# A change to a kernel

A Trainium2 kernel in Tile for eight cores. Each change is traced through the code before it is run; then its result is given, and at the end why.

## The inputs

From the reference program:

~~~python
D_MODEL = 1024
BATCH = 1
SEQ = 512
DEPTH = 2
CHUNK = 64
EPS = 1e-6
N_A_LAYERS = DEPTH // 2
N_B_LAYERS = DEPTH - N_A_LAYERS
SSM_EXPAND = 2
D_INNER = SSM_EXPAND * D_MODEL
SSM_HEAD_DIM = 64
N_SSM_HEADS = D_INNER // SSM_HEAD_DIM
N_SSM_GROUPS = 8
HEADS_PER_GROUP = N_SSM_HEADS // N_SSM_GROUPS
D_STATE = 128
SSM_CONV = 4
D_CONV_CH = D_INNER + 2 * N_SSM_GROUPS * D_STATE
D_IN_PROJ = D_INNER + D_CONV_CH + N_SSM_HEADS
ATT_HEAD_DIM = 64
N_Q_HEADS = D_MODEL // ATT_HEAD_DIM
N_KV_HEADS = 4
Q_PER_KV = N_Q_HEADS // N_KV_HEADS
Q_DIM = N_Q_HEADS * ATT_HEAD_DIM
KV_DIM = N_KV_HEADS * ATT_HEAD_DIM
WINDOW = 128
WINDOW_CHUNKS = WINDOW // CHUNK
D_FF = 2816
FFN_CONV = 3
kernel_name = "yoco_mamba2_swa_sink_convffn"
~~~

The reference program's inputs, by name, type and shape, before any split over the cores:

~~~text
x: bfloat16 [1, 512, 1024]
a_norm_pre: bfloat16 [1, 1024]
a_in_proj: bfloat16 [1, 1024, 6176]
a_conv_w: bfloat16 [1, 4, 4096]
a_conv_b: bfloat16 [1, 4096]
a_dt_bias: bfloat16 [1, 32]
a_a_log: bfloat16 [1, 32]
a_d_skip: bfloat16 [1, 32]
a_gate_norm: bfloat16 [1, 2048]
a_out_proj: bfloat16 [1, 2048, 1024]
a_norm_post: bfloat16 [1, 1024]
kv_norm: bfloat16 [1024]
w_kv: bfloat16 [1024, 512]
b_kv: bfloat16 [512]
b_norm_pre: bfloat16 [1, 1024]
w_q: bfloat16 [1, 1024, 1024]
b_q: bfloat16 [1, 1024]
sinks: bfloat16 [1, 16]
w_o: bfloat16 [1, 1024, 1024]
b_o: bfloat16 [1, 1024]
b_norm_post: bfloat16 [1, 1024]
f_norm_pre: bfloat16 [2, 1024]
f_up: bfloat16 [2, 1024, 5632]
f_conv_w: bfloat16 [2, 3, 5632]
f_conv_b: bfloat16 [2, 5632]
f_down: bfloat16 [2, 2816, 1024]
f_norm_post: bfloat16 [2, 1024]
~~~

## The kernel

This version passes the check below. Parts that the changes do not touch are left out, as marked.

~~~python
from concourse import mybir
import concourse.bass as bass
AX = ("core_a", "core_b", "hbm")
ACT = mybir.ActivationFunctionType
ALU = mybir.AluOpType
BF = mybir.dt.bfloat16
F32 = mybir.dt.float32
LN2 = 0.6931471805599453
def input_shard_spec():
    return {
        "a_out_proj": (None, AX, None),
        "f_down": (None, AX, None),
        "w_q": (None, None, AX),
        "b_q": (None, AX),
        "w_o": (None, AX, None),
        "sinks": (None, AX),
        "a_dt_bias": (None, AX),
        "a_a_log": (None, AX),
        "a_d_skip": (None, AX),
        "a_gate_norm": (None, AX),
    }
class Tl:
    def __init__(self, make, shape, dt, tag, bufs, psum):
        self.make, self.shape, self.dt, self.tag, self.bufs, self.psum = make, list(shape), dt, tag, bufs, psum
        self.real, self.hist, self.ops, self.no, self.bank = None, [], [], 0, None
    def get(self):
        if self.real is None:
            self.real = self.make()
        return self.real
    def __getitem__(self, idx):
        return Vw(self, [], [(0, n) for n in self.shape])[idx]
class Vw:
    def __init__(self, tile, chain, reg):
        self.tile, self.chain, self.reg = tile, chain, reg
    def _n(self, m, *a, **k):
        return Vw(self.tile, self.chain + [(m, a, k)], self.reg)
# ... lines 37 to 49 left out
    def rearrange(self, *a, **k):
        return self._n("rearrange", *a, **k)
    def unsqueeze(self, *a):
        return self._n("unsqueeze", *a)
    def to_broadcast(self, *a):
        return self._n("to_broadcast", *a)
    def mat(self):
        x = self.tile.get()
        for m, a, k in self.chain:
            x = getattr(x, m)(*a, **k)
        return x
    def free(self):
        n = 1
        for lo, hi in self.reg[1:]:
            n *= hi - lo
        return n
    def inner(self):
        return len(self.chain) > 1 and self.chain[-1][0] == "to_broadcast" and self.chain[-2][1] == (2,)
    def small(self):
        return self.tile.dt == BF and not self.tile.psum
def hit(a, b):
    return all(x[0] < y[1] and y[0] < x[1] for x, y in zip(a, b))
def covers(a, b):
    return all(x[0] <= y[0] and y[1] <= x[1] for x, y in zip(a, b))
class Op:
    __slots__ = ("alts", "deps", "i", "start", "end", "inst", "first", "need", "eng", "after", "lat", "nd", "succ", "bank", "ord", "pr")
class Sched:
    def __init__(self, real):
        self.real, self.ops, self.rot, self.late = real, [], {}, 0
    def tile(self, t):
        if t.tag is not None:
            ring = self.rot.setdefault(t.tag, [])
            t.no = len(ring)
            ring.append(t)
    def add(self, alts, writes, reads, after=(), lat=0):
        o = Op()
        o.pr = len(self.ops) + self.late
        o.alts, o.i, o.after, o.lat, o.inst = alts, len(self.ops), list(after), lat, None
        o.first, o.need, o.succ, o.bank, o.ord = [], [], [], None, []
        deps = {d: 1 for d in o.after}
        for v, w in [(r, False) for r in reads] + [(x, True) for x in writes]:
            t = v.tile
            if not t.ops and t.tag is not None:
                o.first.append(t)
            elif t.tag is not None and t.ops[0] is not o:
                o.ord.append(t.ops[0])
            t.ops.append(o)
            vreg = [(0, n) for n in t.shape] if t.psum else v.reg
            for reg, d, dw in t.hist:
                if (dw or w) and d is not o and hit(reg, vreg):
                    deps[d] = 1
            if w:
                t.hist = [h for h in t.hist if not covers(vreg, h[0]) or h[1] is o]
            t.hist.append((vreg, o, w))
        o.deps = list(deps)
        self.ops.append(o)
        return o
    def gap(self, d, o, e):
        if d.eng == e:
            return 0 if e == "pe" else (120 if e != "sp" else 0)
        if d.eng == "pe" or e == "pe":
            return 200
        return 130
    def run(self):
        ops = self.ops
        firsts = {}
        for t_ops in ops:
            for t in t_ops.first:
                ring = self.rot[t.tag]
                if t.no > 0:
                    p = ring[t.no - 1].ops
                    if p and p[0] is not t_ops:
                        t_ops.ord.append(p[0])
                if t.no >= t.bufs:
                    t_ops.need.extend(x for x in ring[t.no - t.bufs].ops if x is not t_ops)
        for o in ops:
            al = {d: 1 for d in o.deps}
            al.update({d: 1 for d in o.need + o.ord})
            o.nd = len(al)
            for d in al:
                d.succ.append(o)
        free = {"pe": 0, "act": 0, "dve": 0, "pool": 0, "sp": 0, "dma": 0}
        cand = [o for o in ops if o.nd == 0]
        for o in ops:
            o.eng = None
        order, opened, queue = [], set(), []
        while cand:
            best = None
            for o in cand:
                if o.bank and o.bank[1] and o.bank[0] in opened:
                    continue
                ch = None
                for e, c, f in o.alts:
                    r = free[e]
                    for d in o.deps:
                        r = max(r, d.end + self.gap(d, o, e))
                    for d in o.need:
                        r = max(r, d.end + self.gap(d, o, e))
                    for d in o.ord:
                        r = max(r, d.start)
                    if e == "sp" and len(queue) >= 8:
                        r = max(r, queue[-8])
                    if ch is None or r + c < ch[0] + ch[2]:
                        ch = (r, e, c, f)
                k = (ch[0], o.pr)
                if best is None or k < best[0]:
                    best = (k, o, ch)
            _, o, (r, e, c, f) = best
            if o.bank:
                (opened.discard if o.bank[2] else opened.add)(o.bank[0])
            o.eng, o.start = e, r
            free[e] = r + c
            o.end = r + c
            if o.lat:
                s = max(free["dma"], r + c + (700 if e == "pool" else 1500))
                free["dma"] = s + o.lat
                o.end = s + o.lat + 700
                if e == "sp":
                    queue.append(o.end)
            order.append((o, f))
            cand.remove(o)
            for x in o.succ:
                x.nd -= 1
                if x.nd == 0:
                    cand.append(x)
        if len(order) != len(ops):
            raise RuntimeError("the operations wait for each other")
        return order
def mat(x):
    if isinstance(x, Vw):
        return x.mat()
    return x
class Eng:
    def __init__(self, S, name):
        self._S, self._name = S, name
    def __getattr__(self, m):
        def call(*a, **k):
            o = self._S.add([self._alt(m, a, k)], *self._rw(m, a, k))
            if self._name == "pe" and a[0].tile.tag != "ps_y":
                t = a[0].tile
                tr = m == "transpose"
                o.bank = (t.bank or id(t), tr or k["start"], tr or k["stop"])
        return call
    def _rw(self, m, a, k):
        w, r = [], []
        for i, x in enumerate(a):
            if isinstance(x, Vw):
                (w if i == 0 else r).append(x)
        for n, x in k.items():
            if isinstance(x, Vw):
                (w if n in ("out", "accum_out") else r).append(x)
        if m == "matmul" and not k.get("start"):
            r.append(a[0])
        return w, r
    def _alt(self, m, a, k):
# ... lines 205 to 217 left out
        elif e == "dve":
# ... lines 219 to 221 left out
            elif m == "tensor_reduce":
                c = 70 + 1.04 * r[0].free()
            elif m == "reciprocal":
                c = 70 + 6.3 * n
            else:
                c = 70 + (0.52 if allbf else 1.04) * n
                if m == "tensor_scalar":
                    c += 55
        else:
            c = 90 + (0.95 if m in ("tensor_copy", "memset") else 2.1) * n
        real = self._S.real[e]
        def emit():
            return getattr(real, m)(*[mat(x) for x in a], **{q: mat(x) for q, x in k.items()})
        return e, c, emit
def kernel(tc, ins, outs):
# ... lines 237 to 239 left out
    NB = 2
    TB = 512 // NB
    OW = TB // 8
    NCH = TB // 128
    NQC = TB // 64
    GROUP = [list(range(8))]
    W3 = (128, 128, 96)
    SC = 2.0 ** -64
    EPS = 1e-6
    S = Sched({"pe": nc.tensor, "act": nc.scalar, "dve": nc.vector, "pool": nc.gpsimd, "sp": nc.sync})
    vec, act, pe, pool_e = Eng(S, "dve"), Eng(S, "act"), Eng(S, "pe"), Eng(S, "pool")
    ENG = {"dve": vec, "act": act, "pool": pool_e}
    def either(m, *a, engs=("dve", "pool"), **k):
        S.add([ENG[e]._alt(m, a, k) for e in engs], *vec._rw(m, a, k))
    def cp(o, i, engs=("act", "dve")):
        alts = [ENG[e]._alt("activation", (o, i, ACT.Copy), {}) if e == "act" else ENG[e]._alt("tensor_copy", (o, i), {})
                for e in engs]
        S.add(alts, [o], [i])
    es = ExitStack()
    with es:
        pp = es.enter_context(tc.sbuf_pool(name="pers", bufs=1))
        wk = es.enter_context(tc.sbuf_pool(name="work", bufs=2))
        ps = es.enter_context(tc.psum_pool(name="ps", bufs=1))
        def T(name, shape, dt=BF):
            t = Tl(None, shape, dt, None, 1, False)
            t.real = pp.tile(list(shape), dt, name=name)
            return t
        def Wt(tag, shape, dt=BF, bufs=2):
            t = Tl(lambda: wk.tile(list(shape), dt, name=tag, tag=tag, bufs=bufs), shape, dt, tag, bufs, False)
            S.tile(t)
            return t
        def P(tag, shape, dt=F32):
            tag = {"pj": "aux", "nrm": "aux", "cp": "ch", "cr": "ch"}.get(tag, tag)
            bufs = {"mm": 3, "aux": 3, "y": 1, "ch": 1}[tag]
            t = Tl(lambda: ps.tile(list(shape), dt, name=tag, tag=tag, bufs=bufs), shape, dt, "ps_" + tag, bufs, True)
            S.tile(t)
            return t
        nc.scalar.preload_act_table_set("natural_log_exp_and_others")
        pid = nc.sync.partition_id()
        kvh = pid // 2
        def ld(dst, src, after=(), eng="sp"):
            shp = 1
            for lo, hi in dst.reg:
                shp *= hi - lo
            holder = []
            def emit():
                inst = S.real[eng].dma_start(out=dst.mat(), in_=src)
                for g in after:
                    tc.add_manual_dep(inst.ins, g.inst.ins.name, mybir.DependencyInfo(
                        mybir.DependencyClass.Sync, mybir.DependencyReason.DATA), reason="keep the DMA queues free")
                return inst
            return S.add([(eng, 360 if eng == "sp" else 100, emit)], [dst], [], after=after, lat=shp * 2 / 340 + 20)
        xtp = [Wt("sb", [128, 2, 1024]) for _ in range(2)]
        prm = T("prm", [128, 128])
# ... lines 294 to 299 left out
        def ldin(off, width, dst):
            ld(win[:, :, dst:dst + width], ip[:, bass.ds(pid * width + off, width)].rearrange("(k p) c -> p k c", p=128))
# ... lines 302 to 345 left out
        ag = [[T(f"ag{s}_{b}", [128, 2, 8, 4, OW]) for b in range(NB)] for s in range(2)] * 2
        rs = [[T(f"rs{s}_{b}", [128, 2, 8, 4 * OW]) for b in range(NB)] for s in range(2)] * 2
        fin = rs[2]
        a0 = [T(f"a0_{b}", [128, 8, TB]) for b in range(NB)]
        g0 = T("g0", [128, 8], F32)
        pt = P("aux", [128, 128], BF)
        pe.transpose(pt[:, 0:8], prm[0:8, :], ident[0:8, 0:8])
        vec.tensor_copy(g0[:], pt[:, 0:8])
        def xnorm(i):
            x = xtp[i // 2][:, i % 2, :]
            junk = Wt("junk", [128, 1024], bufs=2)
            ss = T(f"xss{i}", [128, 1], F32)
            a1 = (junk[:], x, ACT.Square), dict(accum_out=ss[:])
            a2 = (junk[:], x, 1.0, x), dict(op0=ALU.mult, op1=ALU.mult, accum_out=ss[:])
            S.add([act._alt("activation", *a1), vec._alt("scalar_tensor_tensor", *a2)], *act._rw("activation", *a1))
            act.activation(ss[:], ss[:], ACT.Ln, scale=1.0 / 1024, bias=epsc[:])
            act.activation(ss[:], ss[:], ACT.Exp, scale=-0.5)
            vec.tensor_scalar(x, x, ss[:], None, op0=ALU.mult)
            p = P("aux", [128, 8, 128], BF)
            for k in range(8):
                pe.transpose(p[:, k, :], xtp[i // 2][:, i % 2, k * 128:(k + 1) * 128], ident[:])
            o = slice((i % 2) * 128, (i % 2) * 128 + 128)
            vec.tensor_tensor(a0[i // 2][:, 0:4, o], p[:, 0:4, :], g0[:, 0:4].unsqueeze(2).to_broadcast([128, 4, 128]),
                              op=ALU.mult)
            for k in range(4, 8):
                act.activation(a0[i // 2][:, k, o], p[:, k, :], ACT.Copy, scale=g0[:, k:k + 1])
# ... lines 372 to 398 left out
        for i in (0, 1):
            vec.tensor_scalar(diagD[:, i, :], ident[:], dcol[:, i:i + 1], None, op0=ALU.mult)
        allb = [t.real[:] for grp in (ag[:2], rs[:2]) for l in grp for t in l]
        cc = es.enter_context(tc.collective(replica_groups=GROUP, shared_outs=allb, sems=15 * NB))
        sem_i = [0]
        def xchg(dst, src, lat, **k):
            s = cc.sems[sem_i[0]]
            sem_i[0] += 1
            def emit():
                d = dst.mat()
                n = cc.remote_dma_broadcast_einops(d, src.mat(), remote_sem=s, **k)
                cc.wait_inc(s, n, acquire=[d])
            last = [d for _, d, w in src.tile.hist if w][-1]
            S.add([("pool", 150, emit)], [dst], [src], lat=lat)
            return last
        def bcast(dst, src, h):
            return xchg(dst[:, h, :, :, :], src[:, h * 4:h * 4 + 4, :], 728, repeat="R p k t -> S p R k t")
        def a2a(dst, src, h):
            return xchg(dst[:, h, :, :], src[:, h, :, :, :].rearrange("p s k t -> p (s k t)"), 728,
                        rearrange="R p (S f) -> S p R f")
        def sigmoid(v, w, tag="th"):
            e = Wt(tag + "e", [128, TB], F32, 4)
            act.activation(e[0:w, :], v, ACT.Exp, scale=-1.0)
            act.activation(e[0:w, :], e[0:w, :], ACT.Ln, scale=2.0 ** -64, bias=l64[0:w, 0:1])
            act.activation(e[0:w, :], e[0:w, :], ACT.Exp, scale=-1.0)
            return e
        hres = [[T(f"h{i}_{b}", [128, 8, OW], F32) for b in range(NB)] for i in range(2)]
        prmT = T("prmT", [128, 128], F32)
        def gain(r):
            return prmT[:, r:r + 8]
        def rstd(src, tag, p):
            sq = Wt("sq", [128, 8, OW])
            act.activation(sq[:], src, ACT.Square)
            p = p[:, 8, :]
            for k in range(8):
                pe.matmul(p, lhsT=onesk[:], rhs=sq[:, k, :], start=(k == 0), stop=(k == 7))
            r = Wt("r" + tag, [128, OW], F32)
            act.activation(r[:], p, ACT.Ln, bias=epsc[:])
            act.activation(r[:], r[:], ACT.Exp, scale=-0.5)
            return r
        def norm_send(b, h, g, dst):
            hw = h
            if g is not None:
                hw = Wt("hw", [128, 8, OW], F32, 1)
                vec.tensor_tensor(hw[:], h[:], gain(g).unsqueeze(2).to_broadcast([128, 8, OW]), op=ALU.mult)
            r = rstd(h[:], "n", P("cp", [128, 9, OW]))
            hn = Wt("hn", [128, 8, OW])
            for x in (0, 1):
                kx = slice(x * 4, x * 4 + 4)
                vec.tensor_tensor(hn[:, kx, :], hw[:, kx, :], r[:].unsqueeze(1).to_broadcast([128, 4, OW]), op=ALU.mult)
                bcast(dst, hn, x)
        def reduce_residual(b, recv, hin, hout, g, bias):
            pt = P("cp", [128, 9, OW])
            p = pt[:, 0:8, :]
            for x in (0, 1):
                px = pt[:, x * 4:x * 4 + 4, :]
                for R in range(8):
                    pe.matmul(px, lhsT=ident[:], rhs=recv[:, x, R, :].rearrange("p (k t) -> p k t", k=4),
                              start=(R == 0), stop=(R == 7 and not bias))
                if bias:
                    pe.matmul(px, lhsT=ident[:], rhs=bo_b[:, x * 4:x * 4 + 4, :], start=False, stop=True)
            r = rstd(p, "m", pt)
            mw = Wt("mw", [128, 8, OW], F32)
            vec.tensor_tensor(mw[:], p, gain(g).unsqueeze(2).to_broadcast([128, 8, OW]), op=ALU.mult)
            vec.tensor_tensor(mw[:], mw[:], r[:].unsqueeze(1).to_broadcast([128, 8, OW]), op=ALU.mult)
            vec.tensor_tensor(hout, hin[:], mw[:], op=ALU.add)
        def proj_out(b, s, lhs):
            sb = Wt("sb", [128, 2, 8, 4, OW], BF, 2)
            for kk in range(4):
                p = P("pj", [128, 2, TB])
                for i, (w, x) in enumerate(lhs):
                    for j in (0, 1):
                        pe.matmul(p[:, j, :], lhsT=w(kk * 2 + j), rhs=x, start=(i == 0 and j == 0),
                                  stop=(i == len(lhs) - 1 and j == 1), skip_group_check=True)
                o = (kk % 2) * 2
                cp(sb[:, kk // 2, :, o:o + 2, :].rearrange("p s k t -> p k s t"),
                   p[:].rearrange("p k (s t) -> p k s t", s=8))
                if kk % 2 == 1:
                    last = a2a(rs[s][b], sb, kk // 2)
            return last
        def big(p, w, c0, cw_, mv):
            for k in range(8):
                pe.matmul(p, lhsT=w[:, k, c0:c0 + cw_], rhs=mv[k], start=(k == 0), stop=(k == 7))
        def agmv(a):
            return [a[:, k // 4, :, k % 4, :] for k in range(8)]
        prevU = [None] * 4
        H = [T(f"H{i}", [128, 4, 64], F32) for i in range(2)]
        st = {"Hb": None, "hidx": 0}
        dtl, xz = {}, {}
        def mam_in(b):
            mv = [a0[b][:, k, :] for k in range(8)]
            xbc = []
            def xtile(i):
                p = P("mm", [128, TB])
                big(p[:], win, 256 + i * 128, 128, mv)
                U = Wt(f"U{i}", [128, TB + 3])
                if b == 0:
                    pool_e.memset(U[:, 0:3], 0.0)
                else:
                    cp(U[:, 0:3], prevU[i][:, TB:TB + 3], ("act", "dve", "pool"))
                prevU[i] = U
                cp(U[:, 3:TB + 3], p[:])
                pv = P("mm", [128, TB])
                pe.matmul(pv[:], lhsT=cbr[:, i * 128:(i + 1) * 128], rhs=one256[:], start=True, stop=False)
                for j in range(4):
                    pe.matmul(pv[:], lhsT=dg[:, i, j, :], rhs=U[:, j:j + TB], start=False, stop=(j == 3))
                th = sigmoid(pv[:], 128)
                o = Wt(f"xbc{i}", [128, TB])
                vec.scalar_tensor_tensor(o[:], pv[:], SC, th[:], op0=ALU.mult, op1=ALU.mult)
                xbc.append(o)
            xtile(0)
            xtile(1)
# ... lines 511 to 519 left out
            def b4(x):
                return x.unsqueeze(1).to_broadcast([128, NCH, 4])
# ... lines 522 to 524 left out
            act.activation(e[:], e[:], ACT.Ln, bias=1.0)
            vec.scalar_tensor_tensor(dt[:], v[:], 0.0, e[:], op0=ALU.max, op1=ALU.add)
            vec.scalar_tensor_tensor(dA[:], dt[:], -1.0, b4(abc[:]), op0=ALU.mult, op1=ALU.mult)
            dhl = T(f"dhl{b}", [128, 2, NCH, 4])
            vec.tensor_copy(dhl[:, 0, :, :], dA[:])
            vec.tensor_tensor(dhl[:, 1, :, :], dA[:], dhl[:, 0, :, :], op=ALU.subtract)
            pc = P("nrm", [128, NCH, 8])
            pe.matmul(pc[:, :, 0:4], lhsT=tri32[:], rhs=dA[:], start=True, stop=True, skip_group_check=True)
            pe.matmul(pc[:, :, 4:8], lhsT=ones32[:], rhs=dA[:], start=True, stop=True, skip_group_check=True)
            cs = T(f"cs{b}", [128, NCH, 8], F32)
            vec.tensor_copy(cs[:], pc[:])
# ... lines 536 to 543 left out
            for i in range(2):
                p = P("mm", [128, TB])
                big(p[:], win, i * 128, 128, mv)
                th = sigmoid(p[:], 128)
                z = Wt(f"zs{i}", [128, TB], F32)
                vec.scalar_tensor_tensor(z[:], th[:], SC, p[:], op0=ALU.mult, op1=ALU.mult)
                zs.append(z)
            xz[b] = (xbc, zs)
        def mam_ssd(b):
            xbc, zs = xz[b]
            Bt, Ct = xbc[2], xbc[3]
            dt, dhl, cs, dec = dtl[b]
            ly = P("y", [128, 2, TB])
            for i in range(2):
                pe.matmul(ly[:, i, :], lhsT=diagD[:, i, :], rhs=xbc[i][:], start=(i == 0), stop=False, skip_group_check=True)
            for c in range(NCH):
                cs_ = slice(c * 128, (c + 1) * 128)
                bcp = P("aux", [128, 4, 128])
                for j in range(4):
                    for hl in (0, 1):
                        pe.matmul(bcp[:, j, :], lhsT=dhl[:, hl, c, j:j + 1].to_broadcast([128, 128]), rhs=tri[:],
                                  start=(hl == 0), stop=(hl == 1))
                seg = Wt("seg", [128, 4, 128], F32)
                for j in range(4):
                    vec.tensor_scalar(seg[:, j, :], bcp[:, j, :], cs[:, c, j:j + 1], 0.0, op0=ALU.subtract, op1=ALU.min)
                E = Wt("E", [128, 4, 128])
                act.activation(E[:], seg[:], ACT.Exp)
                first = b == 0 and c == 0
                if not first:
                    eB = Wt("eB", [128, 4, 128], bufs=1)
                    act.activation(eB[:], bcp[:], ACT.Exp)
                pc = P("nrm", [128, 128])
                pe.matmul(pc[:], lhsT=Bt[:, cs_], rhs=Ct[:, cs_], start=True, stop=True, skip_group_check=True)
                tp = P("aux", [128, 384], BF)
                for i in range(3):
# ... lines 579 to 605 left out
                M = Wt("M", [128, 4, 128])
                vec.tensor_tensor(M[:], E[:], cbm[:].unsqueeze(1).to_broadcast([128, 4, 128]), op=ALU.mult)
                if not first:
                    CE = Wt("CE", [128, 4, 128], bufs=1)
# ... lines 610 to 638 left out
        def ldrow(r, src, n):
            ld(prm[r:r + n, :], src)
# ... lines 641 to 658 left out
        for l in (0, 1):
            fup.append(T(f"fup{l}", [128, 8, 704]))
            fdn.append(T(f"fdn{l}", [128, 3, 1024]))
        def ld_fup(l, g, kh, after=()):
            ld(fup[l][:, kh * 4:kh * 4 + 4, g * 352:g * 352 + 352],
               ins["f_up"][l, kh * 512:kh * 512 + 512, bass.ds(pid * 352 + g * 2816, 352)].rearrange("(k p) c -> p k c", p=128),
               after)
        def ld_fdn(l, after=()):
            ld(fdn[l][:, 0:2, :], ins["f_down"][l, 0:256, :].rearrange("(k p) c -> p k c", p=128), after)
            ld(fdn[l][0:96, 2, :], ins["f_down"][l, 256:352, :], after)
        for g in (0, 1):
            for kh in (0, 1):
# ... lines 671 to 678 left out
            ld(wkv0[:, :, g, :], ins["w_kv"][:, bass.ds(kvh * 64 + g * 256, 64)].rearrange("(k p) c -> p k c", p=128))
        wq = T("wq", [128, 8, 128])
        ld(wq[:], ins["w_q"][0].rearrange("(k p) c -> p k c", p=128))
        wo = T("wo", [128, 1024])
        ld(wo[:], ins["w_o"][0])
        def late_params():
            pt = P("aux", [128, 128], BF)
            pe.transpose(pt[:], prm[:], ident[:])
            vec.tensor_copy(prmT[:], pt[:])
            px = P("aux", [128, 8, NB * OW], BF)
            for k in range(8):
                pe.transpose(px[:, k, :], xs[:, k * 128:(k + 1) * 128], ident[0:NB * OW, 0:NB * OW])
            for b in range(NB):
                cp(hres[0][b][:], px[:, :, b * OW:(b + 1) * OW])
        late_params()
        fcT = [T(f"fcT{l}", [128, 6, 4], F32) for l in (0, 1)]
        def ffn_params():
            for l in (0, 1):
                pt = P("aux", [128, 6, 4], BF)
                for g in (0, 1):
                    for i, w in enumerate(W3):
                        o = g * 352 + i * 128
                        pe.transpose(pt[0:w, g * 3 + i, :], fcv[:, l, o:o + w], ident[0:4, 0:4])
                for g in (0, 1):
                    vec.tensor_copy(fcT[l][:, g * 3:g * 3 + 2, :], pt[:, g * 3:g * 3 + 2, :])
                    vec.tensor_copy(fcT[l][0:96, g * 3 + 2, :], pt[0:96, g * 3 + 2, :])
# ... lines 705 to 708 left out
        mam_ssd(0)
        reduce_residual(0, rs[0][0], hres[0][0], hres[1][0][:], 8, False)
        norm_send(0, hres[1][0], 16, ag[1][0])
        ffn_params()
        mam_in(1)
        mam_ssd(1)
        reduce_residual(1, rs[0][1], hres[0][1], hres[1][1][:], 8, False)
        norm_send(1, hres[1][1], 16, ag[1][1])
        bo_b = T("bo_b", [128, 8, OW])
        wk_d = T("wk_d", [128, 8, 128])
        wv_d = T("wv_d", [128, 8, 128])
        gb = T("gb", [128, 16])
        bq8 = T("bq8", [128, 1], F32)
        def attn_weights():
            pool_e.tensor_copy(bo_b[:], prmT[:, 72:80].unsqueeze(2).to_broadcast([128, 8, OW]))
            vec.tensor_copy(gb[:], prmT[:, 48:64])
            vec.tensor_scalar(bq8[:], prmT[:, 82:83], 0.125, None, op0=ALU.mult)
            for k in range(0, 8, 2):
                either("tensor_tensor", wq[:, k:k + 2, :], wq[:, k:k + 2, :],
                       gb[:, k:k + 2].unsqueeze(2).to_broadcast([128, 2, 128]), op=ALU.mult)
                for g, dst in ((0, wk_d), (1, wv_d)):
                    for d in (0, 1):
                        either("tensor_tensor", dst[:, k:k + 2, d * 64:d * 64 + 64], wkv0[:, k:k + 2, g, :],
                               gb[:, 8 + k:10 + k].unsqueeze(2).to_broadcast([128, 2, 64]), op=ALU.mult)
        fprev = {}
        def ffn(l, b, s, a):
            lhs = []
            mv = agmv(a)
            f = fcT[l]
            for i, w in enumerate(W3):
                vals = []
                for g in (0, 1):
                    p = P("mm", [128, TB])
                    big(p[0:w, :], fup[l], g * 352 + i * 128, w, mv)
                    t = g * 3 + i
                    U = Wt(f"fU{t}", [128, TB + 2])
                    if b == 0:
                        pool_e.memset(U[:, 0:2], 0.0)
                    else:
                        cp(U[0:w, 0:2], fprev[(l, t)][0:w, TB:TB + 2], ("act", "dve", "pool"))
                    fprev[(l, t)] = U
                    cp(U[0:w, 2:TB + 2], p[0:w, :], ("act",))
                    cv = Wt(f"fcv{g}", [128, TB], F32)
                    a1 = (cv[0:w, :], U[0:w, 0:TB], ACT.Identity), dict(bias=f[0:w, t, 3:4], scale=f[0:w, t, 0:1])
                    a2 = (cv[0:w, :], U[0:w, 0:TB], f[0:w, t, 0:1], f[0:w, t, 3:4]), dict(op0=ALU.mult, op1=ALU.add)
                    S.add([act._alt("activation", *a1), pool_e._alt("tensor_scalar", *a2)], *act._rw("activation", *a1))
                    vec.scalar_tensor_tensor(cv[0:w, :], U[0:w, 1:TB + 1], f[0:w, t, 1:2], cv[0:w, :], op0=ALU.mult,
                                             op1=ALU.add)
                    o = cv if g == 0 else Wt("fval", [128, TB])
                    vec.scalar_tensor_tensor(o[0:w, :], p[0:w, :], f[0:w, t, 2:3], cv[0:w, :], op0=ALU.mult, op1=ALU.add)
                    vals.append(o)
                th = sigmoid(vals[0][0:w, :], w)
                sg = Wt("sg", [128, TB])
                vec.scalar_tensor_tensor(sg[0:w, :], th[0:w, :], SC, vals[0][0:w, :], op0=ALU.mult, op1=ALU.mult)
                gt = Wt(f"gt{i}", [128, TB])
                either("tensor_tensor", gt[0:w, :], sg[0:w, :], vals[1][0:w, :], op=ALU.mult)
                lhs.append((lambda m, i=i, w=w: fdn[l][0:w, i, m * 128:(m + 1) * 128], gt[0:w, :]))
            return proj_out(b, s, lhs)
        ffn(0, 0, 1, ag[1][0])
        reduce_residual(0, rs[1][0], hres[1][0], hres[0][0][:], 32, False)
        norm_send(0, hres[0][0], None, ag[2][0])
        ffn(0, 1, 1, ag[1][1])
        S.late = 500
        attn_weights()
        S.late = 0
        reduce_residual(1, rs[1][1], hres[1][1], hres[0][1][:], 32, False)
        norm_send(1, hres[0][1], None, ag[2][1])
        KT = T("KT", [128, 512])
        NT = 4
        V = [T(f"V{i}", [128, 128]) for i in range(NT)]
        Vx = [T(f"Vx{i}", [128, 128]) for i in range(NT)]
# ... lines 780 to 783 left out
        for b in range(NB):
# ... lines 785 to 795 left out
            big(p[:], wv_d, 0, 128, mv)
            vT = Wt("vT", [128, TB], bufs=1)
            act.activation(vT[:], p[:], ACT.Identity, bias=prmT[:, 84:85])
            sc = P("aux", [128, NQC, 128])
# ... lines 800 to 839 left out
            for q in range(NQC):
                c = b * NQC + q
                v = V[c // 2] if c % 2 == 1 else Vx[c // 2]
                pe.matmul(op[:, q, :, :], lhsT=v[:], rhs=pT[:, q, :], start=True, stop=True, skip_group_check=True)
            oT = Wt("oT", [128, NQC, 64])
            for h in (0, 1):
                sl = slice(64 * h, 64 * h + 64)
                cp(oT[sl, :, :], op[sl, :, h, :])
            proj_out(b, 2, [(lambda m: wo[:, m * 128:(m + 1) * 128], oT[:].rearrange("p c q -> p (c q)"))])
            reduce_residual(b, rs[2][b], hres[0][b], hres[1][b][:], 64, True)
            norm_send(b, hres[1][b], 24, ag[3][b])
        def store(dst, src):
            S.add([("sp", 360, lambda: nc.sync.dma_start(out=dst, in_=src.mat()))], [], [src], lat=200)
        for b in range(NB):
            ffn(1, b, 3, ag[3][b])
            hf = Wt("hf", [128, 8, OW])
            reduce_residual(b, rs[3][b], hres[1][b], hf[:], 40, False)
            po = P("aux", [128, 256], BF)
            for k in range(8):
# ... lines 859 to 862 left out
            vec.tensor_copy(ot[:], po[:])
            fv = fin[b][:].rearrange("p h r f -> p (h r f)").rearrange("p (r f) -> p r f", r=8)
            xchg(fv, ot[:], 1456, repeat="R p f -> S p R f")
            for q in range(4):
                store(out[0, b * TB:(b + 1) * TB, q * 256:(q + 1) * 256].rearrange("(R t) c -> t R c", t=OW),
                      fin[b][q * OW:(q + 1) * OW].rearrange("p h r f -> p (h r f)").rearrange("p (r f) -> p r f", r=8))
        order = S.run()
        E = mybir.EngineType
        with tc.manual_schedule(engines={E.PE, E.Activation, E.DVE, E.Pool, E.SP}):
            last_y = max(j for j, (o, _) in enumerate(order) if any(t.tag == "ps_y" and o in t.ops for t in S.rot["ps_y"]))
            warm, pe_end = None, 0
            for j, (o, f) in enumerate(order):
                if o.eng == "pe":
                    if j > last_y and o.start - pe_end > 600:
                        if warm is None:
                            warm = ps.tile([128, 256], F32, name="warm", tag="y", bufs=1)
                        for _ in range(min(24, int((o.start - pe_end - 200) / 220))):
                            nc.tensor.matmul(warm[:], lhsT=ident.real[:], rhs=wo.real[:, 0:256], start=True, stop=True)
                    pe_end = o.end
                o.inst = f()
~~~

## The check

Each version is built for the chip and then run in the instruction-level simulator with its race detector on. The run must end, and the outputs must be finite and agree with the reference within bounds. A version can fail by a data race, a semaphore race, a deadlock, NaN or inf, wrong values, a read of memory that it has not written, or a refusal by the build. The simulator fills memory that was never written with NaN and refuses most reads of bytes that still belong to an earlier tile. Tile gives a tile its slot at its first write; tiles of one tag take their slots in the order in which the code first writes them, while other ready work may be reordered; a deadlock over slots is found when the kernel is built. The race detector takes semaphore waits and drains, with what follows from them, as order. Queue order serves between TensorE's matmuls and transposes, except in the row-tile case below; on another engine it does not order a compute instruction's write after an earlier compute instruction's read, whatever the distance. It also counts as data races, when nothing orders them, two engines on one PSUM bank and 32-partition quadrant, reads included; two matmuls from different row tiles of one tiling mode into one bank and quadrant; and two Pool instructions in which different Q7 cores both read or both write the same 16 partitions, the cores being counted from each operand's start partition. A wait on an engine's compute instruction covers its earlier compute instructions. Most reads of SBUF or PSUM bytes last written under another tensor's name are refused, padding included.

## Change 1, to the kernel above

~~~diff
--- before.py
+++ after.py
@@ -5,6 +5,27 @@
 ALU = mybir.AluOpType
 BF = mybir.dt.bfloat16
 F32 = mybir.dt.float32
+LATE = [
+    0, 0, 0, 0, 0, 0, -3, 30, 30, 4, -6, 0, 0, 603, -24, -24, -3, 6, -24, -324, 0, -330, -300, -300, -300, -300, 0, 0,
+    -30, -630, -610, 0, 0, 0, 0, 0, 0, 0, 0, 0, 0, 0, -7, 3, 3, 3, -487, -634, -1377, -27, -177, -177, -10, -10, -10,
+    -10, -10, -10, 20, 20, 20, 20, 20, 20, 20, 20, 30, 30, 30, 30, 30, 30, -130, 20, 30, 27, -143, -143, -470, 0, 50,
+    46, 3, -624, 0, 0, 0, 0, 0, 0, 0, 0, 0, 0, 0, 0, 0, 0, 0, 0, 0, 0, 0, 0, 0, 0, 0, 0, 0, 0, 0, 0, 0, 0, 0, 0, 0, 0,
+    0, 0, 0, 0, 0, 0, 0, 0, 77, 77, 107, 77, 77, 77, 77, 77, 77, 77, 77, 77, 77, 77, 110, 107, 157, 80, 80, 77, 83, 83,
+    163, 163, 163, 160, 160, 130, 80, 160, 160, 260, 70, 100, 100, 83, 83, 93, 173, 87, 137, 137, 97, 113, 0, 117, -453,
+    147, 147, -543, -543, 187, 187, 223, 803, 1073, 759, 629, 223, 299, 326, 362, 362, 92, 0, -624, -624, -621, -621,
+    -1482, -1107, -1102, -673, 651, 795, 798, 319, 479, 329, 329, -30, 95, 249, 249, 222, 216, 209, 229, 309, 1509, 306,
+    303, -151, -298, 752, 882, 442, -30, 449, 442, 442, 1642, 1642, 436, 496, 20, 573, 503, 506, 506, 506, 473, 470,
+    326, 23, 23, 20, 617, 17, 17, 17, 17, 17, 157, -73, -70, -73, -70, -70, 77, -73, -73, -73, -70, -70, -70, -60, -60,
+    -60, -60, -60, -60, -60, -50, 30, 30, 27, 27, 27, 27, 27, 27, 0, 0, -3, -3, 0, 0, 0, 0, 0, 0, 0, 0, 0, 0, 636, 613,
+    -70, -593, 4, 4, 7, 7, -3, -10, -7, -10, 150, 150, 160, 490, -140, -743, -596, -569, -602, -76, 0, 0, 0, 0, 0, 0, 0,
+    0, 110, -3, -63, -140, 600, 600, -30, -30, 3, 3, -27, 600, -30, -30, -33, 0, 0, 0, 0, 0, 0, 0, 0, 0, 0, 0, 0, 0, 0,
+    0, 0, 0, 0, 0, 0, 0, -1423, -1473, -993, -923, -923, -913, -879, -906, -900, -290, -890, -923, -636, -726, -749,
+    -743, -1873, -673, -656, -356, -56, 104, 104, -46, 554, -1246, -16, -16, -186, 480, 600, 600, 600, 600, 2104, 2050,
+    1940, 1390, 303, 303, 3, 13, -81, 1037, 957, 1804, 2444, 347, -273, -123, -1600, 0, 0, -1036, 0, -663, -660, 36, 36,
+    -114, -114, -84, -374, 36, 36, 269, -1, -31, -51, 129, 129, 129, 119, 799, 799, 799, 649, 49, 49, -251, -241, 69,
+    69, 379, 559, 80, 346, 419, 409, 943, 943, 133, 613, 1363, 43, 193, 420, 283, 163, 463, 463, 13, 1207, 617, 920,
+    2070, 1990, 1671, 1591, 1164, 1167, 407, 1577, 1511, 1221,
+]
 LN2 = 0.6931471805599453
 def input_shard_spec():
     return {
@@ -72,18 +93,20 @@
 def covers(a, b):
     return all(x[0] <= y[0] and y[1] <= x[1] for x, y in zip(a, b))
 class Op:
-    __slots__ = ("alts", "deps", "i", "start", "end", "inst", "first", "need", "eng", "after", "lat", "nd", "succ", "bank", "ord", "pr")
+    __slots__ = ("alts", "deps", "i", "start", "end", "inst", "first", "need", "eng", "after", "lat", "nd", "succ", "bank", "ord", "seg", "pr")
 class Sched:
-    def __init__(self, real):
-        self.real, self.ops, self.rot, self.late = real, [], {}, 0
+    def __init__(self, real, late):
+        self.real, self.ops, self.rot, self.late, self.n = real, [], {}, late, 0
     def tile(self, t):
         if t.tag is not None:
             ring = self.rot.setdefault(t.tag, [])
             t.no = len(ring)
             ring.append(t)
+    def seg(self):
+        self.n += 1
     def add(self, alts, writes, reads, after=(), lat=0):
         o = Op()
-        o.pr = len(self.ops) + self.late
+        o.seg = self.n
         o.alts, o.i, o.after, o.lat, o.inst = alts, len(self.ops), list(after), lat, None
         o.first, o.need, o.succ, o.bank, o.ord = [], [], [], None, []
         deps = {d: 1 for d in o.after}
@@ -110,51 +133,88 @@
         if d.eng == "pe" or e == "pe":
             return 200
         return 130
+    def prepare(self):
+        ops, clo = self.ops, {}
+        for o in ops:
+            m = 0
+            for d in o.deps:
+                m |= clo[d.i] | (1 << d.i)
+            clo[o.i] = m
+            for d in {d: 1 for d in o.deps + o.ord}:
+                d.succ.append(o)
+        self.pre = {}
+        for ring in self.rot.values():
+            for t in ring:
+                m = 0
+                for x in t.ops:
+                    m |= clo[x.i]
+                self.pre[t] = [u for u in ring if u is not t and m >> u.ops[0].i & 1]
+                t.ops = list({x: 1 for x in t.ops})
     def run(self):
-        ops = self.ops
-        firsts = {}
-        for t_ops in ops:
-            for t in t_ops.first:
-                ring = self.rot[t.tag]
-                if t.no > 0:
-                    p = ring[t.no - 1].ops
-                    if p and p[0] is not t_ops:
-                        t_ops.ord.append(p[0])
-                if t.no >= t.bufs:
-                    t_ops.need.extend(x for x in ring[t.no - t.bufs].ops if x is not t_ops)
+        ops, pre, gap = self.ops, self.pre, self.gap
+        n = len(self.late)
         for o in ops:
-            al = {d: 1 for d in o.deps}
-            al.update({d: 1 for d in o.need + o.ord})
-            o.nd = len(al)
-            for d in al:
-                d.succ.append(o)
+            o.nd = len({d: 1 for d in o.deps + o.ord})
+            o.eng, o.pr = None, o.i + (self.late[o.seg] if o.seg < n else 0)
+        held, rings = set(), {t: [] for t in self.rot}
         free = {"pe": 0, "act": 0, "dve": 0, "pool": 0, "sp": 0, "dma": 0}
-        cand = [o for o in ops if o.nd == 0]
+        order, opened, queue, cand = [], set(), [], {}
+        def enter(o):
+            rs = []
+            for e, c, f in o.alts:
+                r = 0
+                for d in o.deps:
+                    x = d.end + gap(d, o, e)
+                    if x > r:
+                        r = x
+                for d in o.ord:
+                    if d.start > r:
+                        r = d.start
+                rs.append((r, e, c, f))
+            cand[o.i] = (o, rs)
         for o in ops:
-            o.eng = None
-        order, opened, queue = [], set(), []
+            if o.nd == 0:
+                enter(o)
         while cand:
             best = None
-            for o in cand:
+            for o, rs in cand.values():
                 if o.bank and o.bank[1] and o.bank[0] in opened:
                     continue
+                need = ()
+                if o.first:
+                    bad = False
+                    for t in o.first:
+                        ring = rings[t.tag]
+                        if len(ring) >= t.bufs:
+                            need = need + tuple(x for x in ring[-t.bufs].ops if x is not o)
+                        for u in pre[t]:
+                            if u not in held:
+                                bad = True
+                                break
+                    if bad or any(x.eng is None for x in need):
+                        continue
                 ch = None
-                for e, c, f in o.alts:
-                    r = free[e]
-                    for d in o.deps:
-                        r = max(r, d.end + self.gap(d, o, e))
-                    for d in o.need:
-                        r = max(r, d.end + self.gap(d, o, e))
-                    for d in o.ord:
-                        r = max(r, d.start)
-                    if e == "sp" and len(queue) >= 8:
-                        r = max(r, queue[-8])
+                for r, e, c, f in rs:
+                    if free[e] > r:
+                        r = free[e]
+                    for d in need:
+                        x = d.end + gap(d, o, e)
+                        if x > r:
+                            r = x
+                    if e == "sp" and len(queue) >= 8 and queue[-8] > r:
+                        r = queue[-8]
                     if ch is None or r + c < ch[0] + ch[2]:
                         ch = (r, e, c, f)
                 k = (ch[0], o.pr)
                 if best is None or k < best[0]:
-                    best = (k, o, ch)
-            _, o, (r, e, c, f) = best
+                    best = (k, o, ch, need)
+            if best is None:
+                raise RuntimeError("the operations wait for each other")
+            _, o, (r, e, c, f), need = best
+            o.need = list(need)
+            for t in o.first:
+                rings[t.tag].append(t)
+                held.add(t)
             if o.bank:
                 (opened.discard if o.bank[2] else opened.add)(o.bank[0])
             o.eng, o.start = e, r
@@ -167,11 +227,11 @@
                 if e == "sp":
                     queue.append(o.end)
             order.append((o, f))
-            cand.remove(o)
+            del cand[o.i]
             for x in o.succ:
                 x.nd -= 1
                 if x.nd == 0:
-                    cand.append(x)
+                    enter(x)
         if len(order) != len(ops):
             raise RuntimeError("the operations wait for each other")
         return order
@@ -246,7 +306,7 @@
     W3 = (128, 128, 96)
     SC = 2.0 ** -64
     EPS = 1e-6
-    S = Sched({"pe": nc.tensor, "act": nc.scalar, "dve": nc.vector, "pool": nc.gpsimd, "sp": nc.sync})
+    S = Sched({"pe": nc.tensor, "act": nc.scalar, "dve": nc.vector, "pool": nc.gpsimd, "sp": nc.sync}, LATE)
     vec, act, pe, pool_e = Eng(S, "dve"), Eng(S, "act"), Eng(S, "pe"), Eng(S, "pool")
     ENG = {"dve": vec, "act": act, "pool": pool_e}
     def either(m, *a, engs=("dve", "pool"), **k):
@@ -267,12 +327,14 @@
         def Wt(tag, shape, dt=BF, bufs=2):
             t = Tl(lambda: wk.tile(list(shape), dt, name=tag, tag=tag, bufs=bufs), shape, dt, tag, bufs, False)
             S.tile(t)
+            S.seg()
             return t
         def P(tag, shape, dt=F32):
             tag = {"pj": "aux", "nrm": "aux", "cp": "ch", "cr": "ch"}.get(tag, tag)
             bufs = {"mm": 3, "aux": 3, "y": 1, "ch": 1}[tag]
             t = Tl(lambda: ps.tile(list(shape), dt, name=tag, tag=tag, bufs=bufs), shape, dt, "ps_" + tag, bufs, True)
             S.tile(t)
+            S.seg()
             return t
         nc.scalar.preload_act_table_set("natural_log_exp_and_others")
         pid = nc.sync.partition_id()
@@ -352,6 +414,7 @@
         pe.transpose(pt[:, 0:8], prm[0:8, :], ident[0:8, 0:8])
         vec.tensor_copy(g0[:], pt[:, 0:8])
         def xnorm(i):
+            S.seg()
             x = xtp[i // 2][:, i % 2, :]
             junk = Wt("junk", [128, 1024], bufs=2)
             ss = T(f"xss{i}", [128, 1], F32)
@@ -417,6 +480,7 @@
             return xchg(dst[:, h, :, :], src[:, h, :, :, :].rearrange("p s k t -> p (s k t)"), 728,
                         rearrange="R p (S f) -> S p R f")
         def sigmoid(v, w, tag="th"):
+            S.seg()
             e = Wt(tag + "e", [128, TB], F32, 4)
             act.activation(e[0:w, :], v, ACT.Exp, scale=-1.0)
             act.activation(e[0:w, :], e[0:w, :], ACT.Ln, scale=2.0 ** -64, bias=l64[0:w, 0:1])
@@ -437,6 +501,7 @@
             act.activation(r[:], r[:], ACT.Exp, scale=-0.5)
             return r
         def norm_send(b, h, g, dst):
+            S.seg()
             hw = h
             if g is not None:
                 hw = Wt("hw", [128, 8, OW], F32, 1)
@@ -448,6 +513,7 @@
                 vec.tensor_tensor(hn[:, kx, :], hw[:, kx, :], r[:].unsqueeze(1).to_broadcast([128, 4, OW]), op=ALU.mult)
                 bcast(dst, hn, x)
         def reduce_residual(b, recv, hin, hout, g, bias):
+            S.seg()
             pt = P("cp", [128, 9, OW])
             p = pt[:, 0:8, :]
             for x in (0, 1):
@@ -463,6 +529,7 @@
             vec.tensor_tensor(mw[:], mw[:], r[:].unsqueeze(1).to_broadcast([128, 8, OW]), op=ALU.mult)
             vec.tensor_tensor(hout, hin[:], mw[:], op=ALU.add)
         def proj_out(b, s, lhs):
+            S.seg()
             sb = Wt("sb", [128, 2, 8, 4, OW], BF, 2)
             for kk in range(4):
                 p = P("pj", [128, 2, TB])
@@ -486,9 +553,11 @@
         st = {"Hb": None, "hidx": 0}
         dtl, xz = {}, {}
         def mam_in(b):
+            S.seg()
             mv = [a0[b][:, k, :] for k in range(8)]
             xbc = []
             def xtile(i):
+                S.seg()
                 p = P("mm", [128, TB])
                 big(p[:], win, 256 + i * 128, 128, mv)
                 U = Wt(f"U{i}", [128, TB + 3])
@@ -550,6 +619,7 @@
                 zs.append(z)
             xz[b] = (xbc, zs)
         def mam_ssd(b):
+            S.seg()
             xbc, zs = xz[b]
             Bt, Ct = xbc[2], xbc[3]
             dt, dhl, cs, dec = dtl[b]
@@ -682,6 +752,7 @@
         wo = T("wo", [128, 1024])
         ld(wo[:], ins["w_o"][0])
         def late_params():
+            S.seg()
             pt = P("aux", [128, 128], BF)
             pe.transpose(pt[:], prm[:], ident[:])
             vec.tensor_copy(prmT[:], pt[:])
@@ -693,6 +764,7 @@
         late_params()
         fcT = [T(f"fcT{l}", [128, 6, 4], F32) for l in (0, 1)]
         def ffn_params():
+            S.seg()
             for l in (0, 1):
                 pt = P("aux", [128, 6, 4], BF)
                 for g in (0, 1):
@@ -720,6 +792,7 @@
         gb = T("gb", [128, 16])
         bq8 = T("bq8", [128, 1], F32)
         def attn_weights():
+            S.seg()
             pool_e.tensor_copy(bo_b[:], prmT[:, 72:80].unsqueeze(2).to_broadcast([128, 8, OW]))
             vec.tensor_copy(gb[:], prmT[:, 48:64])
             vec.tensor_scalar(bq8[:], prmT[:, 82:83], 0.125, None, op0=ALU.mult)
@@ -732,6 +805,7 @@
                                gb[:, 8 + k:10 + k].unsqueeze(2).to_broadcast([128, 2, 64]), op=ALU.mult)
         fprev = {}
         def ffn(l, b, s, a):
+            S.seg()
             lhs = []
             mv = agmv(a)
             f = fcT[l]
@@ -768,9 +842,7 @@
         reduce_residual(0, rs[1][0], hres[1][0], hres[0][0][:], 32, False)
         norm_send(0, hres[0][0], None, ag[2][0])
         ffn(0, 1, 1, ag[1][1])
-        S.late = 500
         attn_weights()
-        S.late = 0
         reduce_residual(1, rs[1][1], hres[1][1], hres[0][1][:], 32, False)
         norm_send(1, hres[0][1], None, ag[2][1])
         KT = T("KT", [128, 512])
@@ -866,6 +938,7 @@
             for q in range(4):
                 store(out[0, b * TB:(b + 1) * TB, q * 256:(q + 1) * 256].rearrange("(R t) c -> t R c", t=OW),
                       fin[b][q * OW:(q + 1) * OW].rearrange("p h r f -> p (h r f)").rearrange("p (r f) -> p r f", r=8))
+        S.prepare()
         order = S.run()
         E = mybir.EngineType
         with tc.manual_schedule(engines={E.PE, E.Activation, E.DVE, E.Pool, E.SP}):
~~~

### Trace

1. Hunks in order.
- `LATE`: a table of priority offsets; no memory.
- `Op`/`Sched.__init__`: adds slot `seg`, `late` becomes a list, counter `n`.
- `seg()`/`add`: an operation records its segment; `pr` moves to `run`.
- `prepare()`: builds successors, a dependency closure `clo`, and `pre[t]` for each ring tile.
- `run()`: drops the two static rules (first write after the previous tile's first write; `need` from `ring[t.no - t.bufs]`). It builds `rings` in schedule order and takes `need` from `ring[-t.bufs]`. All pool tags and PSUM tags are touched.
- Tail of `run`: `del cand[o.i]`, `enter(x)`.
- Kernel: `Sched(..., LATE)`, `S.seg()` calls in `Wt`, `P` and the builders, `S.late` assignments removed, `S.prepare()` before `S.run()`.

2. `LATE` and `pr`. `self.late[o.seg] if o.seg < n else 0` cannot index out of range. The chosen key is `(ch[0], o.pr)`, so start time is compared first and `LATE` settles only equal starts. The offsets change order, never dependencies.

3. Successor counts. `prepare` appends `o` to `d.succ` once per member of `{deps + ord}`, and `run` sets `o.nd` to the size of the same set. The counts agree. `enter` runs when `nd` is 0, when every dependency already has `end` and `start`. `clo[d.i]` exists because dependencies have lower indices.

4. Are semaphores or remote buffers affected? `s = cc.sems[sem_i[0]]` is taken when the operation is recorded, one per exchange, so a new order keeps the pairing. `ag[3]` is `ag[1]`, `rs[2]` is `rs[0]`. A core can overwrite `ag[1][0]` remotely only after `reduce_residual(0, rs[2][0], ...)`, which needs every core's attention output for b=0. Each of those comes through that core's `ffn(0, 0, ...)`, which read `ag[1][0]`. This is data dependence, not schedule order, and it survives. The same argument holds for `rs[3]` over `rs[1]` and for `fin` over `rs[2]`.

5. Do PSUM accumulation groups still stay whole? `if o.bank and o.bank[1] and o.bank[0] in opened: continue` is kept, with the same open and discard. PSUM history uses the whole tile shape. Nothing changes here.

6. Does the lazy tile creation follow the new order? `Tl.get` calls `self.make()` when the first operation is emitted, so Tile sees tiles of a tag in schedule order, the same order that `rings` records. For a plain tag this agrees. If `ring[-bufs]` has all its operations emitted, a slot can be released.

7. The exclusion `x is not o` in `need`. Question: can the displaced tile be one that `o` itself reads? Such operations exist: `cp(U[0:w, 0:2], fprev[(l, t)][0:w, TB:TB + 2], ...)` is the first write of a new tile of tag `fU{t}` and reads an older tile of that tag. `Wt(f"fU{t}", ...)` has two buffers. Call the four tiles of one tag, in code order, U00 (l=0, b=0), U01, U10, U11. In the old order, U01 was number 1 and took a free slot, and U10 had to wait for all of U00, including U01's copy. U11 displaced U01, which its copy does not read. The exclusion never mattered.

8. The new order for this tag. U10's first write is `pool_e.memset(U[:, 0:2], 0.0)`, since b is 0. It has no reads and a fresh tile, so `deps` is empty. With the `ord` rule gone, `nd` is 0 and it is a candidate from the beginning. Only two things hold it: `len(ring) >= t.bufs` and `pre`.

9. Does `pre[U10]` contain U01? It holds tiles whose first operation lies in the closure of U10's operations. Those lead back through `big` to `ag[3][0]`, then `norm_send(0, ...)`, `rs[2][0]`, attention for b=0, `ag[2][0]`, `rs[1][0]` and `ffn(0, 0, ...)`. That chain includes U00. `ffn(0, 1, ...)` writes `rs[1][1]` and then feeds `hres[0][1]` and `ag[2][1]`. No printed line of the b=0 chain reads these. The copy that reads U10 writes U11, which is new, and depends only on U10. Lines 780 to 783 and the attention body are partly left out; no printed line gives b=0 a dependence on b=1. So `pre[U10]` is U00 alone.

10. First trips. U00's memset has no dependencies and is taken near time zero on Pool. Now `held` has U00, the ring length is 1, below 2, and U10's memset is eligible with `r = free["pool"]`. U01's copy waits for U00's last columns, hence for `ag[1][0]`, many microseconds later. The key compares start first, so no `LATE` entry can hold U10's memset behind that copy. The ring becomes [U00, U10].

11. Then U01's copy comes. `ring[-2]` is U00 and `need` is U00's operations except the copy itself. Once the others are emitted, `bad` is false and `x.eng is None` is false, so the scheduler emits it and sees no cycle. Emission creates U01 through `wk.tile`. Both slots are taken. U10 still awaits layer 1, whose reads are emitted later. U00 is released only after all its accessors, and this very copy is one of them, reading `[TB:TB + 2]`. The instruction needs a slot for its output that is freed only when it has itself run. The `RuntimeError` in `run` does not catch this.

12. Other rings. `U{i}` has only two tiles for two buffers, so its copy displaces nothing. `sb`, `junk`, `hw` and the PSUM tags have no first write that reads an older tile of the same tag in the printed lines. The cycle of step 11 applies to all six `fU` tags.

13. Weighing. Semaphores, remote buffers and accumulation groups close. The fault to be expected first is the slot cycle in `fU{t}`: two slots held by U00 and U10 while U01's first write reads U00. It follows from start-first selection on any engine choice for the copy, and it should show when the kernel is built. The remaining doubt is a dependence hidden in the left-out lines that would put U01 into `pre[U10]`. The forecast is a deadlock over slots.

Verdict before the run: it deadlocks (chance of passing: 22 in 100).

### Result

The version deadlocked.

~~~text
concourse.bass_interp.DeadlockException: Deadlock detected!
Tile fU0_1107 (needed by I-1108, InstTensorCopy from kernel.py::294) is waiting for a slot of tag 'fU0' (without tag= or offset=, a tile's tag is its name) of pool 'work' (bufs=2); all of that tag's slots are held by fU0_243, fU0_251.
Tile mm_1120 (needed by I-1121, InstMatmult from kernel.py::294) is waiting for a slot of tag 'mm' (without tag= or offset=, a tile's tag is its name) of pool 'ps' (bufs=3); all of that tag's slots are held by mm_1067, mm_1084, mm_1102.
If the tiles on a line above must be live at the same time, raise bufs= for their tag or give some of them another tag.
Core 0, ins I-1110, InstTensorScalarPtr from kernel.py::294 deadlocked waiting for instruction I-1108, InstTensorCopy from kernel.py::294 to start in instruction I-1110
Core 0, ins I-1116, InstTensorScalarPtr from kernel.py::294 deadlocked waiting for instruction I-1110, InstTensorScalarPtr from kernel.py::294 to start in instruction I-1116
Core 0, ins I-1130, InstMatmult from kernel.py::2
~~~

## Trying a fix

Step 11 found it: fU0_1107 is U01, I-1108 its copy, and fU0_243 and fU0_251 are U00 and U10. The mm_1120 line follows from it. `pre` must seat such a copied tile before later tiles of its tag; all six `fU` tags are covered.

~~~diff
--- before.py
+++ after.py
@@ -145,9 +145,10 @@
         self.pre = {}
         for ring in self.rot.values():
+            chained = {u for u in ring if any(v is not u and u.ops[0] in v.ops for v in ring)}
             for t in ring:
                 m = 0
                 for x in t.ops:
                     m |= clo[x.i]
-                self.pre[t] = [u for u in ring if u is not t and m >> u.ops[0].i & 1]
+                self.pre[t] = [u for u in ring if u is not t and (m >> u.ops[0].i & 1 or (u.no < t.no and u in chained))]
                 t.ops = list({x: 1 for x in t.ops})
     def run(self):
~~~

U10's memset now waits until U01 is held, so the ring runs U00, U01, U10, U11; U01 finds a free slot and U11 displaces U01, which its copy does not read. No space is added. Rings without such copies keep their free order. The risk is a race or another slot cycle, behind this one, in the parts of the new order that the run never reached. Chance of passing: 82 in 100.

The patched version passed the check.

The pass bears out that, with two buffers, U10's memset must not take its slot before U01 has one. The patch cures the fault and, in the printed lines, gives up only that early opening in `fU{t}`; the patched version was not run on a chip. "The `mm_1120` line follows from it" is likely, not shown by the message alone. The exclusion `if x is not o` still stands, so `run` would still accept a copy that waits for itself. Dropping it alone would not cure the order: with U00 and U10 seated, U01's copy could never be chosen, and `run` would end in its own `RuntimeError`.

## Why change 1 failed

Tile frees a slot only after all accessors of the tile in it, so a first write must not read the tile that it displaces. The rule comes from the code and the message. Before the change `t_ops.ord.append(p[0])` kept first writes of a tag in code order, which protected these lines although the same exclusion stood in `run`.

On a chip. The build stops while the instructions are being ordered, so no program exists and nothing reaches a chip.

The trace in hindsight. Steps 8 to 11 decided it, and their cause is the right one.

Step 2 is false in "The offsets change order, never dependencies": `o.need` is now built from `ring[-t.bufs]` in schedule order, so slot waits follow the offsets too. Data dependencies in `o.deps` do stay fixed.

The first result settles the doubt of step 13 for `fU0`: no left-out line held layer 1's tile behind the b=1 tile. Step 9 rested partly on the left-out attention body. Step 12's extension to all six `fU` tags fits the code, but of these the printed message names only `fU0`. The patched version keeps the rings in schedule order and adds order only for such copied tiles.

To carry over. When a scheduler stops fixing the first-write order of a tag's tiles, check every first write that reads an older tile of the same tag, and whether the first write of a later tile, such as a memset without dependencies, can take the spare slot first.
